# A change to a kernel

A Trainium2 kernel in Tile. Each change is traced through the code before it is run; then its result is given, and at the end why.

## The inputs

From the reference program:

~~~python
D_MODEL = 2048
BATCH = 1
SEQ = 512
DEPTH = 1
CONV_WIDTH = D_MODEL // 2
CONV_K = 3
HEAD_DIM = 128
ATTN_WIDTH = D_MODEL // 2
N_HEADS = ATTN_WIDTH // HEAD_DIM
D_FF = 4 * D_MODEL
BLOCK_Q = 128
EPS = 1e-6
SPLIT_SIZES = (CONV_WIDTH, CONV_WIDTH, CONV_WIDTH,
               ATTN_WIDTH, ATTN_WIDTH, ATTN_WIDTH,
               N_HEADS, D_MODEL, D_MODEL)
IN_COLS = sum(SPLIT_SIZES)
SPLIT_POINTS = tuple(int(v) for v in np.cumsum(SPLIT_SIZES)[:-1])
kernel_name = "hybrid_conv_fox_gated_block"
_drawn_inputs = setup_inputs
def setup_inputs(seed: int = 0) -> dict:
    key = jax.random.key(seed)
    ks = jax.random.split(key, 14)
    nrm = jax.random.normal
    x = nrm(ks[0], (BATCH, SEQ, D_MODEL), jnp.float32)
    g_mix = 1.0 + 0.02 * nrm(ks[1], (DEPTH, D_MODEL), jnp.float32)
    w_in = nrm(ks[2], (DEPTH, D_MODEL, IN_COLS), jnp.float32) * D_MODEL ** -0.5
    b_f = 2.0 + 0.5 * nrm(ks[3], (DEPTH, N_HEADS), jnp.float32)
    b_gate = 0.02 * nrm(ks[4], (DEPTH, 2 * D_MODEL), jnp.float32)
    conv_w = nrm(ks[5], (DEPTH, CONV_K, CONV_WIDTH), jnp.float32) * CONV_K ** -0.5
    w_conv_out = nrm(ks[6], (DEPTH, CONV_WIDTH, D_MODEL), jnp.float32) * CONV_WIDTH ** -0.5
    w_attn_out = nrm(ks[7], (DEPTH, ATTN_WIDTH, D_MODEL), jnp.float32) * ATTN_WIDTH ** -0.5
    w_mix_out = nrm(ks[8], (DEPTH, D_MODEL, D_MODEL), jnp.float32) * D_MODEL ** -0.5
    g_mlp = 1.0 + 0.02 * nrm(ks[9], (DEPTH, D_MODEL), jnp.float32)
    w_ff1 = nrm(ks[10], (DEPTH, D_MODEL, D_FF), jnp.float32) * D_MODEL ** -0.5
    w_ff2 = nrm(ks[11], (DEPTH, D_FF, D_MODEL), jnp.float32) * D_FF ** -0.5
    g_final = 1.0 + 0.02 * nrm(ks[12], (D_MODEL,), jnp.float32)
    return {"x": x, "g_mix": g_mix, "w_in": w_in, "b_f": b_f, "b_gate": b_gate,
            "conv_w": conv_w, "w_conv_out": w_conv_out, "w_attn_out": w_attn_out,
            "w_mix_out": w_mix_out, "g_mlp": g_mlp, "w_ff1": w_ff1, "w_ff2": w_ff2,
            "g_final": g_final}
def setup_inputs(seed=0):
    import zlib
    import numpy as np
    out = dict(_drawn_inputs(seed))
    spreads = {}
    factors = {'g_mix': 2.867, 'b_gate': 8.0, 'g_mlp': 11.716, 'g_final': 8.474}
    for name, (base, spread) in spreads.items():
        noise = np.random.default_rng([zlib.crc32(name.encode()), seed]).standard_normal(out[name].shape)
        drawn = base * np.exp(spread * noise) if base else spread * noise
        out[name] = __import__('jax').numpy.asarray(drawn.astype(out[name].dtype))
    for name, factor in factors.items():
        out[name] = (out[name] * factor).astype(out[name].dtype)
    return out
~~~

## The kernel

This version passes the check below. Parts that the changes do not touch are left out, as marked.

~~~python
from contextlib import ExitStack
import concourse.bass as bass
import concourse.tile as tile
from concourse import mybir
from concourse._compat import with_exitstack
from concourse.masks import make_identity
F32 = mybir.dt.float32
F32R = mybir.dt.float32r
BF16 = mybir.dt.bfloat16
AF = mybir.ActivationFunctionType
ALU = mybir.AluOpType
AX = mybir.AxisListType
P = 128
S = 512
D = 2048
KT = D // P
NT = S // P
HS = S // 2
CW = D // 2
CT = CW // P
AW = D // 2
NH = AW // P
DFF = 4 * D
EPS = 1e-6
NEG = -1.0e30
COL_K, COL_Q = 3 * CW + AW, 3 * CW
COL_AV = 3 * CW + 2 * AW
COL_F = COL_AV + AW
COL_GC = COL_F + NH
COL_GA = COL_GC + D
VW = AW // 4
V1W = (AW // 2 + NH) // 2
QSCALE = float(P) ** -0.5
WBUF, SHIFT, PAD = 33 * 64, 16, 16
ORDER = ("A11", "A12", "S4", "S2", "S3", "S1", "A22")
PLACE = {"A11": 0, "A12": 1, "S4": 2, "S2": 3, "S1": 4, "S3": 5, "A22": 6}
@with_exitstack
def tile_hybrid_block(ctx: ExitStack, tc, x, g_mix, w_in, b_f, b_gate, conv_w, w_conv_out,
# ... lines 39 to 43 left out
    const = ctx.enter_context(tc.tile_pool(name="const", bufs=1))
    stat = ctx.enter_context(tc.tile_pool(name="stat", bufs=2))
    main = ctx.enter_context(tc.tile_pool(name="main", bufs=1))
    pp = ExitStack()
    psum = pp.enter_context(tc.tile_pool(name="psum", bufs=1, space=bass.MemoryType.PSUM, reuse_waits="tile"))
    dram = ctx.enter_context(tc.tile_pool(name="dram", bufs=1, space=bass.MemoryType.DRAM))
    def phase(name):
        return tc.tile_pool(name=name, bufs=1, reuse_waits="tile")
    def bank(i, name):
        return psum.tile([P, S], F32, tag=f"p{i}", name=name)
    def pair(i, dt, name):
        return main.tile([P, 2, D], dt, tag=f"t{i}", name=name)
    def otile(shape, name, dt=F32):
        return main.tile(shape, dt, tag="o", name=name, bufs=5)
    v_d = dram.tile([NT, P, AW], F32, name="v_d")
    kq_d = dram.tile([2, NH, P, S], F32, name="kq_d")
    z_d = dram.tile([3, CT, P, S], F32, name="z_d")
    g_d = dram.tile([2, KT, P, S], F32, name="g_d")
    ys_d = dram.tile([P, 2, CT // 2, 7, HS], F32, name="ys_d")
    held_d = dram.tile([4, 4, P, S], F32, name="held_d")
    f_d = dram.tile([P, 7, KT // 2 - 2, HS], F32, name="f_d")
    hu_d = dram.tile([5, P, 2, HS], F32, name="hu_d")
    a_d = dram.tile([CT, P, S], F32, name="a_d")
    x1_d = dram.tile([NT, P, D], F32, name="x1_d")
    s_d = [dram.tile([P, 2, 4, 7, HS], F32, name=f"s_d{i}") for i in range(DFF // 1024)]
    warm = const.tile([P, 1], F32, name="warm")
    nc.vector.memset(warm, 0.0)
    nc.scalar.activation(out=warm, in_=warm, func=AF.Square)
    ident = const.tile([P, P], F32, name="ident")
    make_identity(nc, ident)
    mhalf = const.tile([P, 1], F32, name="mhalf")
    nc.gpsimd.memset(mhalf, -0.5)
    NV = 4 * KT + 3 * CT
    cols = const.tile([P, NV], F32, name="cols")
    bf = const.tile([P, NH], F32, name="bf")
    fl = const.tile([P, NT, NH], F32, name="fl")
    gmixT, gmlpT = cols[:, 0:KT], cols[:, KT:2 * KT]
    bgT = cols[:, 2 * KT:4 * KT]
    cwT = cols[:, 4 * KT:]
    def split(src, hi, lo, one=1.0):
        nc.scalar.activation(out=hi, in_=src, func=AF.Copy, scale=one)
        nc.vector.tensor_tensor(out=lo, in0=src, in1=hi.bitcast(F32), op=ALU.subtract)
    def sub(out, a, b):
        nc.vector.tensor_tensor(out=out, in0=a, in1=b, op=ALU.subtract)
    def add(out, a, b):
        nc.vector.tensor_tensor(out=out, in0=a, in1=b, op=ALU.add)
    def parts(shape, at=0):
        q, w = shape[1:]
        return tuple(main.tile([P, WBUF], F32R, tag=tag, name=tag, bufs=2)[:, at:at + q * w]
                     .rearrange("p (q c) -> p q c", q=q) for tag in ("th", "tl"))
    otile([P, 2, V1W], "lay")
    for i in range(4):
        main.tile([P, KT // 2, V1W], F32, tag=f"x{i}", name="lay")
    main.tile([P, PAD], F32, tag="pad", name="lay")
# ... lines 98 to 100 left out
    for i in range(8):
        bank(i, "lay")
    def mm_cols(ps, Sx, hi, lo, first, extra=None):
        ps = ps[0].rearrange("p (j s) -> p j s", j=2)
        nq = hi.shape[1]
        for part in range(2):
            for q in range(nq):
# ... lines 108 to 113 left out
                for j in range(2):
# ... lines 115 to 119 left out
                    else:
                        nc.tensor.matmul(o, lo[:, q, js], Sh, start=False, stop=q == nq - 1, skip_group_check=True)
    def mm_rows(ps, Sx, hi, lo, first, extra=None, blocks=range(2)):
        nq, w = hi.shape[1], hi.shape[2]
        for b in blocks:
# ... lines 125 to 127 left out
            for part in range(2):
                for q in range(nq):
# ... lines 130 to 132 left out
                    if part == 0:
                        nc.tensor.matmul(o, Sh, hi[:, q, :], start=begin and q == 0, stop=False, skip_group_check=True)
                        nc.tensor.matmul(o, Sl, hi[:, q, :], start=False, stop=False, skip_group_check=True)
                    else:
                        nc.tensor.matmul(o, Sh, lo[:, q, :], start=False, stop=q == nq - 1, skip_group_check=True)
    def moving(t):
        return lambda q: (t[:, 0, q, :], t[:, 1, q, :])
    free, later = [0, 1, 2, 3], []
    class Group:
        def __init__(self, view, c1, c2, w, ST, mm, banks, put, scale=1.0, extra={}, after={}):
            self.extra, self.after = extra, after
            self.view, self.cs, self.w, self.ST, self.mm, self.banks = view, (c1, c2), w, ST, mm, banks
            self.put, self.scale, self.at = put, scale, {}
            self.nq = view.shape[0] // (2 * P)
        def load(self, i, j):
            t = main.tile([P, self.nq, self.w], F32, tag=f"x{free[0]}", name=f"x{i}{j}")
            self.at[i, j] = free.pop(0)
            c = self.cs[j]
            src = self.view[:, c:c + self.w].rearrange("(q two p) c -> two p q c", two=2, p=P)
            nc.sync.dma_start(out=t, in_=src[i])
            return t
        def acc(self, which):
            return [bank(i, which) for i in self.banks["abcd".index(which)]]
        def run(self, ps, n, src, first):
            hi, lo = parts([P, self.nq, self.w], SHIFT if self.w == HS else 0)
            split(src, hi, lo)
            if n in self.extra:
                self.mm(ps, self.ST(n), hi, lo, first, self.extra[n])
            else:
                self.mm(ps, self.ST(n), hi, lo, first)
            self.after.get(n, lambda: None)()
        def snap(self, ps, scale=1.0):
            s = otile([P, 2, self.w], "o")
            if len(ps) == 1:
                nc.scalar.activation(out=s, in_=ps[0][:, :2 * self.w].rearrange("p (b c) -> p b c", b=2), func=AF.Copy,
                                     scale=scale)
            else:
                for b in range(2):
                    nc.scalar.activation(out=s[:, b, :], in_=ps[b][:, :self.w], func=AF.Copy, scale=scale)
            return s
        def plus(self, s, ps, scale=1.0):
            if len(ps) == 1:
                pairs = [(s, ps[0][:, :2 * self.w].rearrange("p (b c) -> p b c", b=2))]
            else:
                pairs = [(s[:, b, :], ps[b][:, :self.w]) for b in range(2)]
            for o, p in pairs:
                if scale == 1.0:
                    add(o, p, o)
                else:
                    nc.vector.scalar_tensor_tensor(out=o, in0=p, scalar=scale, in1=o, op0=ALU.mult, op1=ALU.add)
        def done(self, *ij):
            free.append(self.at.pop(ij))
        def head(self, keep=False, between=lambda: None, order=((0, 0), (1, 0)), rows=lambda i: None):
            X = self.X = {}
            for i, ij in enumerate(order):
                X[ij] = self.load(*ij)
                rows(i)
            self.a = self.acc("a")
            self.run(self.a, "A11", X[0, 0], True)
            s1 = self.snap(self.a)
            between()
            b = self.acc("b")
            self.run(b, "A12", X[1, 0], True)
            self.plus(s1, b)
            if not keep:
                self.done(0, 0)
                self.done(1, 0)
            self.put(0, 0, s1)
        def quarters(self, *order):
            X = self.X if self.at else {}
            for ij in order:
                if ij not in self.at:
                    X[ij] = self.load(*ij)
            return X
        def tail(self):
            X = self.quarters((0, 1), (1, 1))
# ... lines 209 to 235 left out
        def tail2(self):
            X = self.quarters((0, 1), (0, 0), (1, 1), (1, 0))
            a = self.a
            sub(X[0, 0], X[0, 1], X[0, 0])
            c = self.acc("c")
            self.run(c, "S1", X[0, 0], True)
            sub(X[0, 1], X[1, 1], X[0, 1])
            d = self.acc("d")
            self.run(d, "S3", X[0, 1], True)
            sub(X[0, 1], X[1, 1], X[0, 0])
            self.done(0, 0)
            d1 = self.snap(d, self.scale)
            self.plus(d1, c, self.scale)
            self.run(a, "S2", X[0, 1], False)
            sub(X[1, 0], X[1, 0], X[0, 1])
            self.done(0, 1)
            s2 = self.snap(a)
            while later:
                later.pop(0)()
            self.plus(d1, a, self.scale)
            self.put(1, 1, d1)
            self.run(c, "S4", X[1, 1], False)
            self.done(1, 1)
            s4 = self.snap(c, self.scale)
            self.plus(s4, a, self.scale)
            self.put(0, 1, s4)
            self.run(d, "A22", X[1, 0], False)
            self.done(1, 0)
            self.plus(s2, d)
            self.put(1, 0, s2)
    def eights(t, w=S):
        return tuple(t[:, e].rearrange("p (k s) -> p k s", s=w) for e in range(2))
    def wchunk(view, k0, c0, slot):
        raw = main.tile([P, 4, S], F32, tag=f"x{slot}", name="raw")
        nc.sync.dma_start(out=raw, in_=view[k0 * P:(k0 + 4) * P, c0:c0 + S].rearrange("(q p) c -> p q c", p=P))
        hi, lo = parts([P, 4, S])
        split(raw, hi, lo)
        return hi, lo
    turns, cycle = [0], [0, 3, 2]
    def slot():
        turns[0] += 1
        return cycle[turns[0] % 3]
    def gemm_t(view, kt, c0, act, banks, consume, order=range(4), between={}):
        ps = [bank(i, "pt") for i in banks]
        for k0 in range(0, kt, 4):
# ... lines 281 to 291 left out
            between.get(k0 // 4, lambda: None)()
    def mm3(ps, xh, xl, hi, lo, first, last):
        nc.tensor.matmul(ps, xh, hi, start=first, stop=False)
        nc.tensor.matmul(ps, xh, lo, start=False, stop=False)
        nc.tensor.matmul(ps, xl, hi, start=False, stop=last)
    def gemm_n(view, kt, c0, act, banks, consume, toks=range(NT), between={}):
        ps = {t: bank(i, "pn") for t, i in zip(toks, banks)}
        for k0 in range(0, kt, 4):
            hi, lo = wchunk(view, k0, c0, slot())
            for t in toks:
                for q in range(4):
                    xh, xl = act(k0 + q, t)
                    mm3(ps[t], xh, xl, hi[:, q, :], lo[:, q, :], k0 + q == 0, k0 + q == kt - 1)
            between.get(k0 // 4, lambda: None)()
        for t in toks:
            consume(t, ps[t])
    def rstd_of(part, both=False):
        v = stat.tile([P, 1], F32, tag="v", name="v")
        nc.vector.tensor_reduce(out=v, in_=part, axis=AX.X, op=ALU.add)
        r = stat.tile([P, 1], F32, tag="r", name="r")
        nc.gpsimd.tensor_tensor(out=r, in0=v, in1=mhalf, op=ALU.pow)
        return (v, r) if both else r
    def square_part(src, part, junk):
        nc.scalar.activation(out=junk, in_=src, func=AF.Square, scale=D ** -0.5, accum_out=part)
    class Quarters:
        def __init__(self, ph, gT):
            self.gT = gT
            self.ST = {}
            for n in ("A11", "A12"):
                self.tiles(n)
            self.h1 = self.quad(pair(PLACE["S1"], F32, "h1"))
            self.h2 = self.quad(ph.tile([P, 2, D], F32, tag="h", name="h2"))
            self.H = {(0, 0): self.h1[:, 1], (1, 0): self.h1[:, 0], (0, 1): self.h2[:, 1], (1, 1): self.h2[:, 0]}
        def moving(self, n):
            return moving(self.ST[n])
        def quad(self, t):
            return t.rearrange("p e (q s) -> p e q s", q=KT // 2)
        def tiles(self, n):
            self.ST[n] = self.quad(pair(PLACE[n], F32R, n))
        def put(self, n, src, ts=slice(0, HS), one=1.0):
            split(src[:, :, ts], self.ST[n][:, 0, :, ts], self.ST[n][:, 1, :, ts], one)
        def turn(self, ts, cs, dgs, banks):
            n = S // (P * len(ts))
            out = []
            for c, i in zip(range(cs.start, cs.stop, n), banks):
                pt = bank(i, "ptr").rearrange("p (k s) -> p k s", k=n)
                for k in range(n):
                    for e, t in enumerate(ts):
                        nc.tensor.matmul(pt[:, k, e * P:(e + 1) * P], xin[t][:, (c + k) * P:(c + k + 1) * P], dgs[t],
                                         start=True, stop=True)
                out.append((c, pt))
            return out
        def gained(self, t, turned):
            i, ts = t // 2, slice(t % 2 * P, (t % 2 + 1) * P)
            for c, pt in turned:
                p2 = pt.rearrange("p (q two) b -> p two q b", two=2)
                g2 = self.gT[:, c:c + 4].rearrange("p (q two) -> p two q", two=2)
                for par in range(2):
                    nc.vector.tensor_tensor(out=self.H[i, par][:, c // 2:c // 2 + 2, ts], in0=p2[:, par],
                                            in1=g2[:, par].unsqueeze(2).to_broadcast([P, 2, P]), op=ALU.mult)
        def gained_both(self, i, turned):
            for c, pt in turned:
                for k in range(2):
                    o, g = self.H[i, k][:, c // 2, :], self.gT[:, c + k:c + k + 1]
                    if c % 4:
                        nc.vector.tensor_scalar(out=o, in0=pt[:, k, :], scalar1=g, scalar2=None, op0=ALU.mult)
                    else:
                        nc.scalar.activation(out=o, in_=pt[:, k, :], func=AF.Copy, scale=g)
        def sums(self):
            H = self.H
            add(H[1, 1], H[1, 0], H[1, 1])
            sub(H[1, 0], H[0, 0], H[1, 0])
            sub(H[0, 0], H[1, 1], H[0, 0])
            sub(H[0, 1], H[0, 1], H[0, 0])
            for n, h in (("S4", (0, 1)), ("S2", (0, 0)), ("S3", (1, 0)), ("S1", (1, 1))):
                self.tiles(n)
                self.put(n, H[h])
# ... lines 369 to 372 left out
    def load_rows(t, n, queues):
        w = D // n
        for i in range(n):
            queues[i % len(queues)].dma_start(out=xin[t][:, i * w:(i + 1) * w], in_=x[t * P:(t + 1) * P, i * w:(i + 1) * w])
    load_rows(0, 4, (nc.sync,))
    load_rows(1, 2, (nc.sync,))
    rows = main.tile([NV, P], F32, tag="x3", name="rows")
# ... lines 380 to 388 left out
    ss1 = const.tile([P, NT, 5], F32, name="ss1")
# ... lines 390 to 393 left out
    dgs = {t: main.tile([P, WBUF], F32, tag="th", name="dg", bufs=2)[:, :P] for t in (1, 0)}
    dgs.update((t, dg2[:, t % 2 * P:(t % 2 + 1) * P]) for t in (2, 3))
    def squares(t, n):
        w = D // n
        for i in range(n):
            square_part(xin[t][:, i * w:(i + 1) * w], ss1[:, t, i:i + 1], junk[:, i * w:(i + 1) * w])
    def factors_of(ts):
        n = len(ts)
        v, r = (stat.tile([P, 2], F32, tag=f"{k}2", name=k) for k in "vr")
        t = slice(ts[0], ts[0] + n)
        nc.gpsimd.tensor_tensor(out=v[:, :n], in0=ss1[:, t, 0], in1=ss1[:, t, 4], op=ALU.add)
        nc.gpsimd.tensor_tensor(out=r[:, :n], in0=v[:, :n], in1=mhalf.to_broadcast([P, n]), op=ALU.pow)
        for k, t in enumerate(ts):
            nc.scalar.activation(out=dgs[t], in_=ident, func=AF.Copy, scale=r[:, k:k + 1])
# ... lines 408 to 418 left out
    def store_v(c0, w):
        def put(i, j, v):
            c = c0 + j * w
            n = min(w, AW - c)
            nc.gpsimd.dma_start(out=v_d[2 * i:2 * i + 2, :, c:c + n].rearrange("t p c -> p t c"), in_=v[:, :, :n])
            if n < w:
                add(fl[:, 2 * i:2 * i + 2, :], v[:, :, n:], bf.unsqueeze(1).to_broadcast([P, 2, NH]))
        return put
    def store_kq(hp):
        def put(i, j, v):
            nc.gpsimd.dma_start(out=kq_d[j, 2 * hp:2 * hp + 2, :, i * HS:(i + 1) * HS].rearrange("b p c -> p b c"), in_=v)
        return put
    cV = COL_AV + AW // 2
    gV1 = Group(w_in, cV, cV + V1W, V1W, Q1.moving, mm_rows, ((0, 1), (2, 3), (6, 7), (4, 5)), store_v(AW // 2, V1W))
    gV0 = Group(w_in, COL_AV, COL_AV + VW, VW, Q1.moving, mm_rows, ((4,), (3,), (6,), (7,)), store_v(0, VW))
    def kq(hp, banks):
        return Group(w_in, COL_K + hp * HS, COL_Q + hp * HS, HS, Q1.moving, mm_cols, banks, store_kq(hp), QSCALE,
                     extra={"S3": "first"})
    def steady(n):
        return ((2 + n % 2,), (3 - n % 2,), (0,), (1,))
    def whole(g):
        g.head(True)
        g.tail2()
# ... lines 442 to 446 left out
    Q1.tiles("A22")
# ... lines 448 to 459 left out
    def at(name, shape=None, dt=F32):
        return pb.tile(shape or [P, S], dt, tag="at", name=name, bufs=6)
    fa = const.tile([P, NT, NH], F32, name="fa")
# ... lines 463 to 465 left out
    lf = const.tile([P, NT, NH], F32, name="lf")
# ... lines 467 to 480 left out
    cn = const.tile([P, NT, NH], F32, name="cn")
    nc.vector.tensor_scalar(out=cn.rearrange("p t h -> p (t h)"), in0=pcn[:, :NT * NH], scalar1=-1.0, scalar2=None,
                            op0=ALU.mult)
    identb = const.tile([P, P], BF16, name="identb")
    nc.vector.tensor_copy(identb, ident)
    maskb = const.tile([P, P], BF16, name="maskb")
# ... lines 487 to 489 left out
    cparts = pb.tile([96, S], BF16, name="cparts")
    nc.gpsimd.memset(cparts, 0.0)
    c1 = at("c1", [NH, S])
# ... lines 493 to 497 left out
    c2 = at("c2", [NH, S])
    nc.vector.tensor_tensor(out=c2, in0=c1, in1=c1b, op=ALU.subtract)
    nc.vector.tensor_copy(cparts[64:64 + NH, :], c2)
    sel = pb.tile([96, NH, P], BF16, name="sel")
# ... lines 502 to 507 left out
    def m1(name):
        mt[0] += 1
        return bank(4 + mt[0] % 4, name)
    def attend(h):
# ... lines 512 to 517 left out
        for qi in range(NT):
# ... lines 519 to 524 left out
            nm = stat.tile([P, 1], F32, tag="nm", name="nm")
            nc.vector.tensor_reduce(out=nm, in_=sc[:, :n], axis=AX.X, op=ALU.max, negate=True)
            bias = stat.tile([P, 1], F32, tag="bias", name="bias")
# ... lines 528 to 530 left out
            sm = stat.tile([P, 1], F32, tag="sm", name="sm")
            nc.scalar.activation(out=p[:, :n], in_=sc[:, :n], func=AF.Exp, bias=bias, accum_out=sm)
            rs = stat.tile([P, 1], F32, tag="rs", name="rs")
# ... lines 534 to 545 left out
    begin = {(q, k): const.tile([P, 1], F32, name=f"begin{q}{k}") for q in range(CT // 2) for k in range(3)}
    for b in begin.values():
        nc.vector.memset(b, 1.0)
    seen = const.tile([P, 1], F32, name="seen")
    def signal(m, i, j, v):
        for q in range(CT // 2):
            for k, place in enumerate(((4 + 2 * q, 0, 0), (4 + 2 * q, 1, 1), (5 + 2 * q, 0, 0))):
                if place == (m, i, j):
                    nc.scalar.activation(out=seen, in_=v[:, 0, 0:1], func=AF.Copy, scale=begin[q, k])
    def conv_load(q):
        tiles = []
        for e in range(2):
            t = {n: pq.tile([P, S], F32, tag=f"{n}{e}", name=n) for n in ("cb", "cc", "cv")}
            for k, n in enumerate(("cb", "cc", "cv")):
                nc.gpsimd.dma_start(out=t[n], in_=z_d[k, 2 * q + e])
            t["u"] = pq.tile([P, S + 2], F32, tag=f"u{e}", name="u")
            tiles.append(t)
        return tiles
    def conv_tile(q, e, t):
        nc.gpsimd.memset(begin[q, e], 1.0)
        f, u, y = 2 * q + e, t["u"], t["cv"]
        nc.gpsimd.memset(u[:, 0:2], 0.0)
        nc.vector.scalar_tensor_tensor(out=u[:, 2:], in0=t["cv"], scalar=begin[q, e], in1=t["cc"], op0=ALU.mult,
                                       op1=ALU.mult)
        w = [cwT[:, i * CT + f:i * CT + f + 1] for i in range(3)]
        nc.vector.tensor_scalar(out=y, in0=u[:, 0:S], scalar1=w[0], scalar2=None, op0=ALU.mult)
        for i in (1, 2):
            nc.vector.scalar_tensor_tensor(out=y, in0=u[:, i:S + i], scalar=w[i], in1=y, op0=ALU.mult, op1=ALU.add)
        nc.vector.tensor_tensor(out=y, in0=t["cb"], in1=y, op=ALU.mult)
    def conv_sums(q, tiles):
# ... lines 576 to 582 left out
        for t, h, n, w in ((even, tiles[0]["u"], 0, HS), (odd, tiles[1]["u"], 1, S), (s13, tiles[1]["cc"], 3, S),
                           (s24, tiles[1]["cb"], 5, S)):
            split(t[:, :w], h[:, :w].bitcast(F32R), t[:, :w])
            for e, o in enumerate((h, t)):
                nc.gpsimd.dma_start(out=ys_d[:, e, q, n:n + w // HS], in_=o[:, :w].rearrange("p (n s) -> p n s", s=HS))
    def apart(i, name="S4", row=4):
        spare = bank(i, "spare")
        def extra(q, Sh, h):
            if q == row:
                nc.tensor.matmul(spare[:, :192], h[:, :P], Sh[:, :192], start=True, stop=True)
        return {name: extra}
    pairs_in = {}
    def ahead(m):
        if m % 2 == 0 and 4 <= m < 4 + CT:
            pairs_in[m // 2 - 2] = conv_load(m // 2 - 2)
    def behind(m):
        if 4 <= m < 4 + CT:
            q = m // 2 - 2
            if m % 2 == 0:
                for e in range(2):
                    conv_tile(q, e, pairs_in[q][e])
            else:
                conv_sums(q, pairs_in.pop(q))
    n = 0
    for g in (4, 2, 0, 5, 3, 1):
        def put_z(i, j, v, g=g, n=n):
            f = 4 * (g % 2) + 2 * j
            nc.gpsimd.dma_start(out=z_d[g // 2, f:f + 2, :, i * HS:(i + 1) * HS].rearrange("b p c -> p b c"), in_=v)
            signal(n, i, j, v)
# ... lines 612 to 623 left out
    for f in range(0, KT, 2):
        def put_g(i, j, v, f=f, n=n):
            for b in range(2):
                k = j * KT + f + b
                nc.scalar.activation(out=v[:, b, :], in_=v[:, b, :], func=AF.Sigmoid, bias=bgT[:, k:k + 1])
            nc.gpsimd.dma_start(out=g_d[j, f:f + 2, :, i * HS:(i + 1) * HS].rearrange("b p c -> p b c"), in_=v)
            signal(n, i, j, v)
        if n == 4 + CT:
# ... lines 632 to 634 left out
            araw = [pr.tile([P, 4, S], F32, tag=f"araw{i}", name="araw") for i in range(2)]
# ... lines 636 to 642 left out
    YS = {}
    def load_y(t, names, at):
        for e in range(2):
            nc.gpsimd.dma_start(out=t[:, e].bitcast(F32), in_=ys_d[:, e, :, at:at + len(names)])
        for e, n in enumerate(names):
            YS[n] = moving(t[:, :, :, e])
    for place, names, first in ((0, ("A11", "A12"), 0), (1, ("S1", "S3"), 3), (5, ("S2", "S4"), 5)):
        load_y(main.tile([P, 2, CT // 2, 2, HS], F32R, tag=f"t{place}", name="ys"), names, first)
# ... lines 651 to 654 left out
    def aact(k):
        return tuple(e[:, k % 4, :] for e in split_of[k // 4])
    ph.close()
    ph = ExitStack()
    pc_ = ph.enter_context(phase("pc"))
    load_y(pc_.tile([P, 2, CT // 2, 1, HS], F32R, tag="y22", name="ys"), ("A22",), 2)
    cycle[:], turns[0] = [i for i in free if i != 1], 2
    class Columns(Group):
        def load(self, i, j):
            if (1 - i, j) not in self.at:
                self.at[i, j] = main.tile([P, 2, self.nq, self.w], F32, tag=f"x{slot()}", name=f"y{j}")
            else:
                self.at[i, j] = self.at[1 - i, j]
            t, c = self.at[i, j][:, i], self.cs[j]
            src = self.view[:, c:c + self.w].rearrange("(q two p) c -> two p q c", two=2, p=P)
            nc.sync.dma_start(out=t, in_=src[i])
            return t
        def done(self, *ij):
            self.at.pop(ij)
    class Products:
        def __init__(self):
            self.at = {}
        def tile(self, t, units):
            for e, u in enumerate(units):
                self.at[u] = t[:, e]
        def place(self, k, units):
            self.tile(main.tile([P, 4, 2, 2, HS], F32R, tag=f"t{k}", name="M"), units)
        def moving(self, n):
            return lambda q: tuple(self.at[n, q // 2][:, e, q % 2, :] for e in range(2))
        def quads(self, c, t):
            (a11, a12), (a21, a22) = ([h[:, par] for par in range(2)] for h in t)
            def put(n, src):
                split(src, self.at[n, c][:, 0], self.at[n, c][:, 1])
            s1 = []
            def one():
                s1.append(otile([P, 2, HS], "s1"))
                add(s1[0], a21, a22)
                put("S1", s1[0])
            def three():
                sub(a21, a11, a21)
                put("S3", a21)
            def two():
                sub(a11, s1[0], a11)
                put("S2", a11)
            def four():
                sub(a12, a12, a11)
                put("S4", a12)
            return {"A11": lambda: put("A11", a11), "A12": lambda: put("A12", a12), "S1": one, "S3": three, "S2": two,
                    "S4": four, "A22": lambda: put("A22", a22)}
    M = Products()
    merged, quads3 = {}, {}
    def conv_out(c, banks):
        def put(i, j, v):
            ts = slice(i * HS, (i + 1) * HS)
            nc.gpsimd.dma_start(out=held_d[c, 2 * j:2 * j + 2, :, ts].rearrange("k p s -> p k s"), in_=v)
        whole(Columns(w_conv_out, c * S, c * S + HS, HS, YS.get, mm_cols, tuple((b,) for b in banks), put,
                      extra={"A11": "first", "S3": "first"}))
    whole_of = {}
    def onto(c, j, g, op):
        if c in whole_of:
            o = whole_of[c][:, :, j % 2, j // 2, :]
            nc.vector.tensor_tensor(out=o, in0=o, in1=g.rearrange("p (h s) -> p h s", h=2), op=op)
        else:
            for h in range(2):
                o = merged[c][h][:, j % 2, j // 2, :]
                nc.vector.tensor_tensor(out=o, in0=o, in1=g[:, h * HS:(h + 1) * HS], op=op)
    def bring(c):
        if c < 3:
            t = main.tile([P, 2, 2, 2, HS], F32, tag="x1", name="merged")
            merged[c] = t[:, 0], t[:, 1]
            whole_of[c] = t
        else:
            merged[c] = [pm.tile([P, 2, 2, HS], F32, tag=f"f{i}", name="merged") for i in range(2)]
        for h in range(2):
            for par in range(2):
                nc.gpsimd.dma_start(out=merged[c][h][:, par], in_=held_d[c, par::2, :, h * HS:(h + 1) * HS].rearrange(
                    "j p s -> p j s"))
        for j in range(4):
            hg = otile([P, S], "hg")
            nc.gpsimd.dma_start(out=hg, in_=g_d[0, 4 * c + j])
            onto(c, j, hg, ALU.mult)
    def attn_out(c, banks, last=False, **how):
        def cons_at(j, ps):
            g = otile([P, S], "gt")
            nc.sync.dma_start(out=g, in_=g_d[1, 4 * c + j])
            nc.vector.tensor_tensor(out=g, in0=ps, in1=g, op=ALU.mult)
            onto(c, j, g, ALU.add)
            if last and j == 2:
                M.place(2, [(n, 3) for n in ("A11", "A12", "S1", "S3")])
                M.place(3, [(n, 3) for n in ("S2", "S4", "A22")])
                quads3.update(M.quads(3, merged[3]))
                quads3["A11"]()
            if last and j == 3:
                quads3["A12"]()
        gemm_t(w_attn_out, CT, c * S, aact, banks, cons_at, **how)
    def all_of(c):
        for step in M.quads(c, merged[c]).values():
            step()
        bring(c + 1)
    lower, upper = range(4), range(4, 8)
    M.place(4, [(n, 0) for n in ("A11", "A12", "S1", "S3")])
    M.place(6, [("S2", 0), ("S4", 0), ("A22", 0), ("A22", 1)])
    conv_out(0, lower)
    attn_out(0, upper, between={0: lambda: bring(0)})
    conv_out(1, lower)
    attn_out(1, upper, between={0: lambda: all_of(0)})
    conv_out(2, lower)
    conv_out(3, upper)
    M.place(0, [("A11", 1), ("A12", 1), ("A11", 2), ("A12", 2)])
    M.place(1, [("S1", 1), ("S3", 1), ("S1", 2), ("S3", 2)])
    M.place(5, [("S2", 1), ("S4", 1), ("S2", 2), ("S4", 2)])
    ph.close()
    ph = ExitStack()
    pm = ph.enter_context(phase("pm"))
    M.tile(pm.tile([P, 1, 2, 2, HS], F32R, tag="m22", name="M"), [("A22", 2)])
    attn_out(2, lower, between={0: lambda: all_of(1)})
    attn_out(3, upper, between={0: lambda: all_of(2)}, order=(0, 2, 1, 3), last=True)
    n = turns[0] + 1
    free[:] = [cycle[(n + i) % 3] for i in range(3)] + [1]
    ss2 = const.tile([P, NT, 9], F32, name="ss2")
    nc.vector.memset(ss2[:, :, 8:9], EPS)
    Q2 = {}
    def second_moving(n):
        return moving(Q2[n])
    PARTS = ("A11", "A12", "A22", "S1", "S3", "S2", "S4")
    def begin_part(n, k):
        Q2[n] = pair(k, F32R, n).rearrange("p e (q s) -> p e q s", q=KT // 2)
        nc.gpsimd.dma_start(out=Q2[n][:, 1, :KT // 2 - 2].bitcast(F32), in_=f_d[:, PARTS.index(n)])
    def split_part(n):
        lo = Q2[n][:, 1, :KT // 2 - 2]
        split(lo.bitcast(F32), Q2[n][:, 0, :KT // 2 - 2], lo)
    class Mix:
        def __init__(self, g):
            self.g, self.last = g, g == 3
            self.F = [pm.tile([P, 2, 2, HS], F32, tag=f"f{i}", name="f") for i in range(2)]
            self.x, self.missing = {}, []
            self.rows(0, 0, pm.tile([P, 2, HS], F32, tag="xr", name="xr"))
        def rows(self, i, j, t):
            c = self.g * S + j * HS
            nc.gpsimd.dma_start(out=t, in_=x[i * HS:(i + 1) * HS, c:c + HS].rearrange("(t p) c -> p t c", p=P))
            self.x[i, j] = t
        def put(self, i, j, v):
            g = self.g
            c = g * S + j * HS
            add(v, v, self.x.pop((i, j)))
            for t in range(2):
                square_part(v[:, t, :], ss2[:, 2 * i + t, 2 * g + j:2 * g + j + 1], bank(4, "junk")[:, :HS])
            nc.gpsimd.dma_start(out=x1_d[2 * i:2 * i + 2, :, c:c + HS].rearrange("t p c -> p t c"), in_=v)
            waiting.append(lambda: self.turn(i, j, v))
            if (i, j) == (0, 0):
                self.rows(1, 1, otile([P, 2, HS], "xr"))
                self.rows(0, 1, pm.tile([P, 2, HS], F32, tag="xr", name="xr"))
        def turn(self, i, j, v):
            g = self.g
            k = 4 * g + 2 * j
            pt = bank(5 + (2 * i + j) % 3, "ptr").rearrange("p (two s) -> p two s", two=2)
            for par in range(2):
                for t in range(2):
                    nc.tensor.transpose(pt[:, par, t * P:(t + 1) * P], v[:, t, par * P:(par + 1) * P], ident)
            gs = [gmlpT[:, k + par:k + par + 1] for par in range(2)]
            if self.last and i == 0:
                for par, n in enumerate(("A11", "A12")):
                    if n not in Q2:
                        self.missing.append((n, par, j))
                        continue
                    hi, lo = (Q2[n][:, e, 2 * g + j, :] for e in range(2))
                    nc.scalar.activation(out=hi, in_=pt[:, par, :], func=AF.Copy, scale=gs[par])
                    nc.vector.scalar_tensor_tensor(out=lo, in0=pt[:, par, :], scalar=gs[par], in1=hi.bitcast(F32),
                                                   op0=ALU.mult, op1=ALU.subtract)
            for par in range(2):
                nc.scalar.activation(out=self.F[i][:, par, j, :], in_=pt[:, par, :], func=AF.Copy, scale=gs[par])
            if (i, j) == (0, 1) and not self.last:
                for par, n in enumerate(("A11", "A12")):
                    self.out(n, self.F[0][:, par])
        def supply(self):
            for n, par, j in self.missing:
                split(self.F[0][:, par, j], *(Q2[n][:, e, 2 * self.g + j, :] for e in range(2)))
        def fourth(self):
            self.rows(1, 0, otile([P, 2, HS], "xr"))
        def out(self, n, src):
            g = self.g
            if self.last:
                split(src, Q2[n][:, 0, 2 * g:], Q2[n][:, 1, 2 * g:])
            else:
                nc.gpsimd.dma_start(out=f_d[:, PARTS.index(n), 2 * g:2 * g + 2], in_=src)
        def sums(self):
            (a11, a12), (a21, a22) = ([f[:, par] for par in range(2)] for f in self.F)
            s1 = pm.tile([P, 2, HS], F32, tag="s1", name="s1")
            add(s1, a21, a22)
            sub(a21, a11, a21)
            sub(a11, s1, a11)
            sub(a12, a12, a11)
            self.parts = {"S1": s1, "S3": a21, "S2": a11, "S4": a12, "A22": a22}
            if not self.last:
                for n, src in self.parts.items():
                    self.out(n, src)
    waiting = []
    def turn_waiting():
        while waiting:
            waiting.pop(0)()
    class Steps(dict):
        def add(self, n, *fs):
            self.setdefault(n, []).extend(fs)
        def get(self, n, default):
            return lambda: [f() for f in dict.get(self, n, [])]
    before = None
    for g in range(4):
        mix = Mix(g)
        after = Steps()
        if g == 0:
            for n, n2 in zip(("A12", "S1", "S3", "S2", "S4"), ("S1", "S3", "S2", "S4", "A22")):
                after.add(n, quads3[n2])
        for n in ("A11", "S1", "S4", "A22"):
            after.add(n, turn_waiting)
        if before:
            after.add("A11", before.sums)
        after.add("S2", mix.fourth)
        if g == 3:
            after.add("A12", lambda: begin_part("A11", 0))
            after.add("S1", lambda: split_part("A11"))
            after.add("S3", lambda: begin_part("A12", 4))
            after.add("S2", lambda: split_part("A12"), mix.supply)
            after.add("S4", lambda: begin_part("S1", 1))
        group = Group(w_mix_out, g * S, g * S + HS, HS, M.moving, mm_rows, steady(g), mix.put, after=after,
                      extra={"A12": "first"})
        group.head(True)
        group.tail2()
        before = mix
    def factors(common, r):
        ms = const.tile([P, NT], F32, name="ms")
        nc.vector.tensor_reduce(out=ms, in_=ss2, axis=AX.X, op=ALU.add)
        nc.gpsimd.tensor_tensor(out=r, in0=ms, in1=mhalf.to_broadcast([P, NT]), op=ALU.pow)
        ones = const.tile([P, P], F32, name="ones")
        nc.vector.memset(ones, 1.0 / S)
        pt = bank(6, "mean")
        nc.tensor.matmul(pt[:, :NT], ones, ms, start=True, stop=True)
        mean, back = (const.tile([P, 1], F32, name=n) for n in ("mean", "back"))
        nc.vector.tensor_reduce(out=mean, in_=pt[:, :NT], axis=AX.X, op=ALU.add)
        nc.gpsimd.tensor_tensor(out=common, in0=mean, in1=mhalf, op=ALU.pow)
        nc.vector.reciprocal(out=back, in_=common)
        nc.vector.tensor_scalar(out=r, in0=r, scalar1=back, scalar2=None, op0=ALU.mult)
        nc.vector.tensor_tensor(out=r, in0=r, in1=r, op=ALU.mult)
    held, first_held, AHEAD = [], [], 5
    def put_u(g):
        quarters = {}
        def square(v, out):
            nc.scalar.activation(out=out, in_=v, func=AF.Square)
        def sums(j):
            r = pf.tile([P, 7, HS], F32, tag="r", name="r")
# ... lines 904 to 914 left out
            h = pf.tile([P, 7, HS], F32R, tag="rh", name="rh")
# ... lines 916 to 920 left out
        def hold():
            c = pf.tile([P, 2, HS], F32, tag="c", name="c")
            square(quarters[0, 0], c)
            held.append(c)
        def fetch(g):
            c = pf.tile([P, 2, HS], F32, tag="c", name="c")
            nc.gpsimd.dma_start(out=c, in_=hu_d[g])
            held.append(c)
        if g == 0:
            first_held.append(lambda: fetch(0))
        def put(i, j, v):
            nc.scalar.activation(out=v, in_=v, func=AF.Relu, scale=common)
            quarters[i, j] = v
            if (i, j) == (0, 0) and g < AHEAD:
                square(v, v)
                nc.gpsimd.dma_start(out=hu_d[g], in_=v)
            elif (i, j) == (0, 0):
                later.append(hold)
            elif j == 0:
                later.append(lambda: sums(0))
                if g + 1 < AHEAD:
                    later.append(lambda: fetch(g + 1))
            elif (0, 1) in quarters and (1, 1) in quarters:
                sums(1)
        return put
    def ff1(g, banks):
        return Group(w_ff1, g * S, g * S + HS, HS, second_moving, mm_cols, banks, put_u(g),
                     extra={"S3": "first"} if g < AHEAD else apart(0, "S2", 0))
    common, turned = const.tile([P, 1], F32, name="common"), const.tile([P, NT], F32, name="turned")
    def behind_heads(*names):
        for n in names:
            split_part(n)
            mix.out(n, mix.parts[n])
    heads = [ff1(g, ((a,), (3,), (1,), (7,))) for g, a in enumerate((5, 0, 2, 4, 5))]
    heads[0].after = Steps(A11=[turn_waiting, mix.sums], A12=[lambda: factors(common, turned)])
    heads[0].head(False, lambda: begin_part("S3", 2))
    behind_heads("S1")
# ... lines 958 to 975 left out
    US = ((4, ("A11", "A12")), (1, ("S2", "S3")), (3, ("S1", "A22")), (2, ("S4",)))
    def load_sums(seg, ks, ST):
        for k in ks:
            place, names = US[k]
            t = main.tile([P, 2, 4, len(names), HS], F32R, tag=f"t{place}", name="us")
            for e in range(2):
                nc.gpsimd.dma_start(out=t[:, e].bitcast(F32), in_=s_d[seg][:, e, :, 2 * k:2 * k + len(names)])
            for e, n in enumerate(names):
                ST[n] = moving(t[:, :, :, e])
    for g in range(AHEAD, DFF // S):
        group = ff1(g, ((2 + 2 * (g % 2),), (3,), (1 if g < DFF // S - 1 else 2,), (7,)))
        group.head(True, order=((0, 0), (0, 1), (1, 0)))
# ... lines 988 to 997 left out
    pairs = ph.enter_context(tc.tile_pool(name="pairs", bufs=1, space=bass.MemoryType.PSUM, reuse_waits="tile"))
    xp = [pair(i, F32, "x1") for i in (5, 6)]
    x1 = [xp[t // 2][:, t % 2] for t in range(NT)]
    ss3 = const.tile([P, NT, 5], F32, name="ss3")
    nc.vector.memset(ss3[:, :, 4:5], EPS)
    NSEG, NW = DFF // 1024, 1024
    in_rows = set()
    def place(i, j, cg, e):
        t, c = 2 * i + e, 2 * cg + j
        return t, c, x1[t][:, c * S:(c + 1) * S]
    def onto_rows(i, j, cg, ps, e, r=None):
        t, c, xs = place(i, j, cg, e)
        nc.vector.scalar_tensor_tensor(out=xs, in0=ps[e], scalar=turned[:, t:t + 1] if r is None else r, in1=xs,
                                       op0=ALU.mult, op1=ALU.add)
    def finish(i, j, cg, ps, e):
        onto_rows(i, j, cg, ps, e)
        t, c, xs = place(i, j, cg, e)
        square_part(xs, ss3[:, t, c:c + 1], otile([P, S], "junk"))
    def gain(t, one):
        xs = x1[t][:, :2 * S]
        nc.vector.scalar_tensor_tensor(out=xs, in0=xs, scalar=one, in1=gf[:, :2 * S], op0=ALU.mult, op1=ALU.mult)
    class Final:
        def __init__(self, t):
            self.t, self.x = t, x1[t]
            self.v, self.r = rstd_of(ss3[:, t, :], both=True)
        def columns(self, c, q):
            cs = slice(c * S, (c + 1) * S)
            if c < 2:
                nc.scalar.activation(out=self.x[:, cs], in_=self.x[:, cs], func=AF.Copy, scale=self.r)
            else:
                nc.vector.scalar_tensor_tensor(out=self.x[:, cs], in0=self.x[:, cs], scalar=self.r, in1=gf[:, cs],
                                               op0=ALU.mult, op1=ALU.mult)
            q.dma_start(out=out[self.t * P:(self.t + 1) * P, cs], in_=self.x[:, cs])
        def all(self):
            self.columns(0, nc.sync)
            self.columns(3, nc.sync)
            self.columns(1, nc.scalar)
            self.columns(2, nc.sync)
    def residual(i, j, cg):
        c = 2 * cg + j
        old = pg.tile([P, 2, S], F32, tag="old", name="old", bufs=2)
        nc.gpsimd.dma_start(out=old, in_=x1_d[2 * i:2 * i + 2, :, c * S:(c + 1) * S].rearrange("t p c -> p t c"))
        for e in range(2):
            t, _, xs = place(i, j, cg, e)
            nc.vector.scalar_tensor_tensor(out=xs, in0=xs, scalar=turned[:, t:t + 1], in1=old[:, e], op0=ALU.mult,
                                           op1=ALU.add)
        in_rows.add((i, j, cg))
    def banks2(i, name):
        return tuple(pairs.tile([P, S], F32, tag=f"q{i}{e}", name=name) for e in range(2))
    def unit(seg, cg, ST):
# ... lines 1048 to 1051 left out
        X, at = {}, {}
        end = seg == NSEG - 1 and cg == 1
        for i, j in ((0, 1), (1, 1), (0, 0), (1, 0)) if end else ((0, 0), (1, 0), (0, 1), (1, 1)):
            at[i, j] = free.pop(0)
            t = main.tile([P, 4, S], F32, tag=f"x{at[i, j]}", name=f"y{i}{j}")
# ... lines 1057 to 1059 left out
            X[i, j] = t
        def run(ps, n, src, first):
            hi, lo = parts([P, 4, S])
            split(src, hi, lo)
            mm_rows(ps, ST[n], hi, lo, first)
        last = seg == NSEG - 1
        begun = set()
        def into(i, j, ps, end=False):
            for e in range(2):
                xs = place(i, j, cg, e)[2]
                if last and end:
                    finish(i, j, cg, ps, e)
                elif seg == 0 and (i, j) not in begun:
                    nc.scalar.activation(out=xs, in_=ps[e], func=AF.Copy)
                elif (i, j, cg) in in_rows:
                    onto_rows(i, j, cg, ps, e)
                else:
                    add(xs, ps[e], xs)
            begun.add((i, j))
        t2 = main.tile([P, 4, S], F32, tag="t0", name="t2")
        if end:
            one = const.tile([P, 1], F32, name="one")
# ... lines 1082 to 1100 left out
            p4 = (main.tile([P, 4, S], F32R, tag="t0", name="th4"),
                  main.tile([P, 4, S], F32R, tag=f"x{at[0, 1]}", name="tl4"))
# ... lines 1103 to 1142 left out
    for seg in range(NSEG):
        ST = us0
        if seg > 0:
            ST = {}
            load_sums(seg, range(4), ST)
        if seg == 1:
            gf = pg.tile([P, D], F32, tag="h", name="gf")
# ... lines 1150 to 1153 left out
_INS = ['x', 'g_mix', 'w_in', 'b_f', 'b_gate', 'conv_w', 'w_conv_out', 'w_attn_out', 'w_mix_out', 'g_mlp',
        'w_ff1', 'w_ff2', 'g_final']
_OUTS = [((1, 512, 2048), 'float32')]
def kernel(**inputs):
# ... lines 1158 to 1164 left out
    for name in _INS:
        a = _np.ascontiguousarray(inputs[name])
        arrays[f"in_{name}_dram"] = a
        args.append(nc.dram_tensor(f"in_{name}_dram", a.shape, _mybir.dt.from_np(a.dtype), kind="ExternalInput").ap())
    for i, (shape, dtype) in enumerate(_OUTS):
        dt = _mybir.dt.from_np(_np.dtype(dtype))
        args.append(nc.dram_tensor(f"out_{i}_dram", shape, dt, kind="ExternalOutput").ap())
# ... lines 1172 to 1177 left out
~~~

## The check

Each version is built for the chip and then run in the instruction-level simulator with its race detector on. The run must end, and the outputs must be finite and agree with the reference within bounds. A version can fail by a data race, a semaphore race, a deadlock, NaN or inf, wrong values, a read of memory that it has not written, or a refusal by the build. The simulator fills memory that was never written with NaN and refuses most reads of bytes that still belong to an earlier tile. Tile gives a tile its slot at its first write; tiles of one tag take their slots in the order in which the code first writes them, while other ready work may be reordered; a deadlock over slots is found when the kernel is built. The race detector takes semaphore waits and drains, with what follows from them, as order. Queue order serves between TensorE's matmuls and transposes, except in the row-tile case below; on another engine it does not order a compute instruction's write after an earlier compute instruction's read, whatever the distance. It also counts as data races, when nothing orders them, two engines on one PSUM bank and 32-partition quadrant, reads included; two matmuls from different row tiles of one tiling mode into one bank and quadrant; and two Pool instructions in which different Q7 cores both read or both write the same 16 partitions, the cores being counted from each operand's start partition. A wait on an engine's compute instruction covers its earlier compute instructions. Most reads of SBUF or PSUM bytes last written under another tensor's name are refused, padding included.

## Change 1, to the kernel above

~~~diff
--- before.py
+++ after.py
@@ -139,8 +139,8 @@
         return lambda q: (t[:, 0, q, :], t[:, 1, q, :])
     free, later = [0, 1, 2, 3], []
     class Group:
-        def __init__(self, view, c1, c2, w, ST, mm, banks, put, scale=1.0, extra={}, after={}):
-            self.extra, self.after = extra, after
+        def __init__(self, view, c1, c2, w, ST, mm, banks, put, scale=1.0, extra={}, after={}, shift=SHIFT):
+            self.extra, self.after, self.shift = extra, after, shift
             self.view, self.cs, self.w, self.ST, self.mm, self.banks = view, (c1, c2), w, ST, mm, banks
             self.put, self.scale, self.at = put, scale, {}
             self.nq = view.shape[0] // (2 * P)
@@ -154,7 +154,7 @@
         def acc(self, which):
             return [bank(i, which) for i in self.banks["abcd".index(which)]]
         def run(self, ps, n, src, first):
-            hi, lo = parts([P, self.nq, self.w], SHIFT if self.w == HS else 0)
+            hi, lo = parts([P, self.nq, self.w], self.shift if self.w == HS else 0)
             split(src, hi, lo)
             if n in self.extra:
                 self.mm(ps, self.ST(n), hi, lo, first, self.extra[n])
@@ -246,12 +246,12 @@
             self.done(0, 0)
             d1 = self.snap(d, self.scale)
             self.plus(d1, c, self.scale)
+            while later:
+                later.pop(0)()
             self.run(a, "S2", X[0, 1], False)
             sub(X[1, 0], X[1, 0], X[0, 1])
             self.done(0, 1)
             s2 = self.snap(a)
-            while later:
-                later.pop(0)()
             self.plus(d1, a, self.scale)
             self.put(1, 1, d1)
             self.run(c, "S4", X[1, 1], False)
@@ -259,6 +259,34 @@
             s4 = self.snap(c, self.scale)
             self.plus(s4, a, self.scale)
             self.put(0, 1, s4)
+            self.run(d, "A22", X[1, 0], False)
+            self.done(1, 0)
+            self.plus(s2, d)
+            self.put(1, 0, s2)
+        def tail3(self):
+            X = self.quarters((0, 1), (0, 0), (1, 1), (1, 0))
+            a = self.a
+            sub(X[0, 0], X[0, 1], X[0, 0])
+            c = self.acc("c")
+            self.run(c, "S1", X[0, 0], True)
+            sub(X[0, 0], X[1, 1], X[0, 0])
+            d1 = self.snap(c)
+            self.run(a, "S2", X[0, 0], False)
+            sub(X[1, 0], X[1, 0], X[0, 0])
+            self.done(0, 0)
+            s2 = self.snap(a)
+            self.plus(d1, a)
+            self.run(c, "S4", X[1, 1], False)
+            sub(X[0, 1], X[1, 1], X[0, 1])
+            self.done(1, 1)
+            s4 = self.snap(c)
+            self.plus(s4, a)
+            self.put(0, 1, s4)
+            d = self.acc("d")
+            self.run(d, "S3", X[0, 1], True)
+            self.done(0, 1)
+            self.plus(d1, d)
+            self.put(1, 1, d1)
             self.run(d, "A22", X[1, 0], False)
             self.done(1, 0)
             self.plus(s2, d)
@@ -704,9 +732,19 @@
     M = Products()
     merged, quads3 = {}, {}
     def conv_out(c, banks):
+        gates = {}
+        for i, j in ((0, 0), (1, 1), (0, 1), (1, 0)):
+            gates[i, j] = pc_.tile([P, 2, HS], F32, tag="hg", name="gates", bufs=4)
+            k = 4 * c + 2 * j
+            nc.gpsimd.dma_start(out=gates[i, j], in_=g_d[0, k:k + 2, :, i * HS:(i + 1) * HS].rearrange("k p s -> p k s"))
+        if c == 0:
+            place_merged(c)
         def put(i, j, v):
             ts = slice(i * HS, (i + 1) * HS)
-            nc.gpsimd.dma_start(out=held_d[c, 2 * j:2 * j + 2, :, ts].rearrange("k p s -> p k s"), in_=v)
+            o = whole_of[c][:, i, :, j, :] if c == 0 else v
+            nc.vector.tensor_tensor(out=o, in0=v, in1=gates[i, j], op=ALU.mult)
+            if c > 0:
+                nc.gpsimd.dma_start(out=held_d[c, 2 * j:2 * j + 2, :, ts].rearrange("k p s -> p k s"), in_=o)
         whole(Columns(w_conv_out, c * S, c * S + HS, HS, YS.get, mm_cols, tuple((b,) for b in banks), put,
                       extra={"A11": "first", "S3": "first"}))
     whole_of = {}
@@ -718,21 +756,18 @@
             for h in range(2):
                 o = merged[c][h][:, j % 2, j // 2, :]
                 nc.vector.tensor_tensor(out=o, in0=o, in1=g[:, h * HS:(h + 1) * HS], op=op)
-    def bring(c):
+    def place_merged(c):
         if c < 3:
-            t = main.tile([P, 2, 2, 2, HS], F32, tag="x1", name="merged")
+            t = whole_of[c] = main.tile([P, 2, 2, 2, HS], F32, tag="x1", name="merged")
             merged[c] = t[:, 0], t[:, 1]
-            whole_of[c] = t
         else:
             merged[c] = [pm.tile([P, 2, 2, HS], F32, tag=f"f{i}", name="merged") for i in range(2)]
+    def bring(c):
+        place_merged(c)
         for h in range(2):
             for par in range(2):
                 nc.gpsimd.dma_start(out=merged[c][h][:, par], in_=held_d[c, par::2, :, h * HS:(h + 1) * HS].rearrange(
                     "j p s -> p j s"))
-        for j in range(4):
-            hg = otile([P, S], "hg")
-            nc.gpsimd.dma_start(out=hg, in_=g_d[0, 4 * c + j])
-            onto(c, j, hg, ALU.mult)
     def attn_out(c, banks, last=False, **how):
         def cons_at(j, ps):
             g = otile([P, S], "gt")
@@ -755,7 +790,7 @@
     M.place(4, [(n, 0) for n in ("A11", "A12", "S1", "S3")])
     M.place(6, [("S2", 0), ("S4", 0), ("A22", 0), ("A22", 1)])
     conv_out(0, lower)
-    attn_out(0, upper, between={0: lambda: bring(0)})
+    attn_out(0, upper)
     conv_out(1, lower)
     attn_out(1, upper, between={0: lambda: all_of(0)})
     conv_out(2, lower)
@@ -864,21 +899,22 @@
         if g == 0:
             for n, n2 in zip(("A12", "S1", "S3", "S2", "S4"), ("S1", "S3", "S2", "S4", "A22")):
                 after.add(n, quads3[n2])
-        for n in ("A11", "S1", "S4", "A22"):
+        for n in ("A11", "S1", "A22") if g < 3 else ("A11", "S1", "S3"):
             after.add(n, turn_waiting)
         if before:
             after.add("A11", before.sums)
-        after.add("S2", mix.fourth)
-        if g == 3:
+        if g < 3:
+            after.add("S2", mix.fourth)
+        else:
             after.add("A12", lambda: begin_part("A11", 0))
             after.add("S1", lambda: split_part("A11"))
-            after.add("S3", lambda: begin_part("A12", 4))
-            after.add("S2", lambda: split_part("A12"), mix.supply)
-            after.add("S4", lambda: begin_part("S1", 1))
+            after.add("S4", mix.fourth)
+            after.add("S3", lambda: begin_part("A12", 4), lambda: split_part("A12"), mix.supply)
+            after.add("A22", lambda: begin_part("S1", 1))
         group = Group(w_mix_out, g * S, g * S + HS, HS, M.moving, mm_rows, steady(g), mix.put, after=after,
-                      extra={"A12": "first"})
+                      shift=16 * g)
         group.head(True)
-        group.tail2()
+        (group.tail2 if g < 3 else group.tail3)()
         before = mix
     def factors(common, r):
         ms = const.tile([P, NT], F32, name="ms")
~~~

### Trace

1. The diff in order.
 - `Group.__init__` and `run`: new `shift`, an offset inside tags `th`/`tl`.
 - `tail2`: the `later` loop moves ahead of S2 and `s2 = self.snap(a)`.
 - `tail3`: new product order with X slots, banks a, c, d and tag `o`.
 - `conv_out`: new `gates` tiles in `pc_` (tag `hg`, 4 buffers) read from `g_d[0]`. For c == 0 the product goes to `whole_of[0]` (tag `x1`), otherwise through `held_d`.
 - `place_merged`/`bring`: split apart, with the `hg` otiles gone. `attn_out(0)` loses its `between`.
 - Mix loop: the `turn_waiting` hooks, `fourth`, `begin_part` and `split_part` move; `extra` goes; `shift=16 * g`; g = 3 uses `tail3`.

2. Shift bounds. `w_mix_out` has 2048 rows, so nq = 8 and q*w = 8*256 = 2048. `WBUF` is 2112. At g = 0 the slice is [0, 2048), at g = 2 it is [32, 2080), at g = 3 it is [48, 2096). All lie inside, and `split` writes all of the slice that the matmuls read. Without `extra`, A12 calls `mm_rows` as A11 already does.

3. Does the moved `later` loop reverse anything? The list keeps its order: `sums(0)` of the previous group, then `fetch` of this one, both appended by the previous group's `put(1,0)`. So tag `c` is consumed before it is refilled. The `o` tile of the previous quarter (1,0) is read before this group's s2 is made, which lowers the load on the five buffers. The body of `sums` is partly unseen. Nothing printed turns against the move.

4. Algebra of `tail3`. X00 becomes T1 = B12-B11, and c = S1*T1. X00 becomes B22-T1 = T2, and d1 = c. Then a = P1 + S2*T2; X10 becomes B21-T2; s2 = a; d1 = c+a. c gains S4*B22, so s4 = c+a, quarter (0,1). X01 becomes B22-B12, and d = S3*X01; d1+d is quarter (1,1). d gains A22*X10, and s2+d is quarter (1,0). These equal `tail2`'s results. Each X is overwritten only after its last product, and `scale` is 1 for this group. Values hold.

5. Gates. For c, j the tile takes blocks 4c+2j and 4c+2j+1 at token half i, shape [P, 2, 256], as v has. Load order (0,0), (1,1), (0,1), (1,0) is the put order of `head` and `tail2`, so four buffers rotate cleanly. `whole_of[0][:, i, :, j, :]` has parity b and index j, where `onto` looks for block 2j+b. The `held_d` path for c > 0 stores already gated data and `bring` no longer gates. `whole_of` is bound before the first call. `pc_` grows to 8 KiB (`y22`) plus 4*2 KiB = 16 KiB; the later `pm` pool holds 4+4+4+2+2 = 16 KiB, so that size fits there. The total at this point cannot be formed. All operands are SBUF on VectorE.

6. Tag `x1` at c = 0: `cycle` excludes 1, so the `Columns` loads never take `x1`. The tile is first written at `put(0,0)` of `conv_out(0)` and read through `attn_out(0)` and `all_of(0)`, and `bring(1)` comes after its reads.

7. Tag `o` in the Mix loop, five buffers. For g < 3 the order is s1, xr11, d1, xr10, s2, s4, with the s1 of `quads3` after the first s1 at g = 0. At s4 the live ones are d1 (now turned only after A22), xr10 and s2; s1 was turned after S1 and xr11 was read in `put(1,1)`. Four are live with s4. For g = 3 the order is s1, xr11, d1, s2, xr10, s4. With s4 that is five live once s1 has gone, and s1 goes after S1. It fits.

8. M places at g = 3. `begin_part("A12", 4)` after S3: place 4 holds A11, A12, S1, S3 of c = 0, and only A22 is still to run. `begin_part("S1", 1)` after A22: place 1 is finished. A12 is missing for j = 0 (turn after S1) and for j = 1 (turn at the head of the S3 list). Both land in `missing`, and `supply` runs later in the same S3 list. Each part of Q2 gets its bytes.

9. Which turns remain after g = 3, and where do they go? Hooks with `turn_waiting` are A11, S1, S3. At S3 the list holds (0,1), put before S3. `self.put(1, 1, d1)` comes after `self.run(d, "S3", ...)`, so after that hook. The A22 hook has only `begin_part`. `put(1,0)` follows. So `waiting` leaves the loop with (1,1) and (1,0). In the old code (1,1) was put before S4 and turned at S4; only (1,0) was left.

10. The next call is `heads[0].after = Steps(A11=[turn_waiting, mix.sums], ...)`, inside `heads[0].head`. `heads[0]` is `ff1(0, ((5,), (3,), (1,), (7,)))`. `self.a = self.acc("a")` takes `bank(5)`, tag `p5`, one buffer. `run(self.a, "A11", ...)` writes it and then calls the hook. `turn(1, 1, d1)` computes bank 5 + (2*1+1) % 3 = 5 and makes `bank(5, "ptr")`, also tag `p5`. The old leftover (1,0) gave 5 + 2 % 3 = 7, bank d of that group, not yet in use.

11. Can that `ptr` tile get its slot? It needs the release of heads[0]'s a, which follows every accessor of a. `snap(self.a)` is emitted later but could run. The question is whether a is used again. `head` keeps it on `self.a`, and both printed tails do `a = self.a` and `self.run(a, "S2", ..., False)`, adding onto it. The heads take a banks 5, 0, 2, 4, 5, distinct for four in turn, which fits accumulators kept open. The body of `tail` is partly left out, but the Winograd sum needs A11's product with S2's in a.

12. Closing the loop: run S2 of heads[0] needs `Q2["S2"]`, whose last columns come from `mix.sums` on `F[1]`. `F[1][:, :, 1]` is written by `turn(1,1)` from `pt`. So `ptr` waits for a's release, the release waits for the S2 accumulation, and that waits for the part built from `ptr`. Reordering ready work cannot open this, because tag `p5` is handed out in first-write order (a by A11, then `ptr`).

13. Elsewhere in the loop: at A11 of g = 1..3 the leftover is (1,0), bank 7, and `steady` uses banks 0 to 3, while the junk uses bank 4. No clash there, so the cycle at heads[0] is the only one.

14. Weighing: shifts, algebra, gates and the `o` buffers hold. The dropped turn between `put(1,1)` and the first head sends a transpose to bank 5 while heads[0] keeps its A11 sum there. This needs no particular schedule. Unseen is which tail `heads[0]` calls; the kept attribute supports a further use of `self.a`. The forecast is a slot deadlock found at the build.

Verdict before the run: it deadlocks (chance of passing: 6 in 100).

### Result

The version deadlocked.

~~~text
DeadlockException: Deadlock detected!
Tile ptr_12987 (needed by I-12988, InstMatmult from kernel.py::848) is waiting for a slot of tag 'p5' of pool 'psum' (bufs=1); all of that tag's slots are held by a_12934.
Tile x10_13648 (needed by I-13649, InstDMACopy from kernel.py::152) is waiting for a slot of tag 'x3' of pool 'main' (bufs=1); all of that tag's slots are held by x01_13345.
Tile x01_13762 (needed by I-13763, InstDMACopy from kernel.py::152) is waiting for a slot of tag 'x2' of pool 'main' (bufs=1); all of that tag's slots are held by x11_13349.
Tile x00_13764 (needed by I-13765, InstDMACopy from kernel.py::152) is waiting for a slot of tag 'x1' of pool 'main' (bufs=1); all of that tag's slots are held by x10_13351.
Tile th_13466 (needed by I-13468, InstActivation from kernel.py::84) is waiting for a slot of tag 'th' (without tag= or offset=, a tile's tag is its name) of pool 'main' (bufs=2); all of that tag's slots are held by th_13355, th_13409.
Tile x11_13766 (needed by I-13767, InstDMACopy from kernel.py::152) is waiting for a slot of tag 'x0' of pool 'main' (bufs=1); all of that tag's slots are held by x00_13646.
If the tiles on a line above must be live at the same time, raise bufs= for their tag or give some of them another tag.
  line 1208, in kernel: with _tile.TileContext(nc) as tc:
~~~

## Trying a fix

Steps 9 to 12 found this fault. The message's ptr_12987 is `turn(1, 1)`'s tile, a_12934 is heads[0]'s accumulator, and both want the one buffer of 'p5'. The repair must turn (1,1) before that head, so `turn_waiting` returns to A22 at g = 3.

~~~diff
--- before.py
+++ after.py
@@ -900,5 +900,5 @@
             for n, n2 in zip(("A12", "S1", "S3", "S2", "S4"), ("S1", "S3", "S2", "S4", "A22")):
                 after.add(n, quads3[n2])
-        for n in ("A11", "S1", "A22") if g < 3 else ("A11", "S1", "S3"):
+        for n in ("A11", "S1", "A22") if g < 3 else ("A11", "S1", "S3", "A22"):
             after.add(n, turn_waiting)
         if before:
~~~

At A22 the list holds only (1,1), so its transpose takes bank 5 before heads[0] claims it. Only (1,0) then reaches the head, in bank 7. d1 leaves tag `o` earlier, so no buffer count grows, and A22 adds to bank 1. The remaining risk is a fault that the deadlock hid in later code, such as the moved `later` loop or the changed order of `free`, where several lines are left out. Chance of passing: 82 in 100.

The patched version passed the check.

The run confirms that the turn of (1,1) at A22 lets the build finish and that the outputs agree; the patched version was not run on a chip. It cures the fault and gives up only the later place of that turn, behind the A11 product of `heads[0]`. "The repair must turn (1,1) before that head" is too strong: `turn` could give that tile bank 6, where `heads[0]` keeps no accumulator.

## Why change 1 failed

The rule is the code's and the message's: `bank` tiles have one buffer per tag, and a slot is held until all its users are done. An accumulator that stays open for a later product therefore cannot share its bank with a tile that is first written after the accumulator and that this product depends on.

Before the change, `turn_waiting` hung on S4, after `put(1,1)`, so bank 5 was read out before the head began.

On a chip. The build stops while the instructions are being ordered, so no program exists and nothing reaches a chip.

The trace in hindsight. The forecast was right. Steps 9 to 12 decided it: two leftover turns, bank 5 + 3 % 3 = 5, and a dependence of the S2 product of `heads[0]` on that turn. The recount gives banks 5, 6, 7, 5 for the four quarters in the order (0,0), (0,1), (1,0), (1,1), five `o` buffers live at s4 for g = 3, and slices ending at 2096 of 2112, all as written. The use of `self.a` after the head rested on which tail `heads[0]` calls, and that call is left out; the message settles it by naming the holder. The doubts on `sums` in step 3 and on the space total in step 5 are settled by the patched version, which keeps those lines and passes.

To carry over. When a reordering moves a `put` past the last hook that drains a deferred list, list what is left over and compute the bank each leftover takes against the accumulators the next group already holds open and feeds from it.
